# A change to a kernel

A Trainium2 kernel in raw Bass for eight cores. Each change is traced through the code before it is run; then its result is given, and at the end why.

## The inputs

From the reference program:

~~~python
D_MODEL = 1024
BATCH = 32
SEQ = 256
DEPTH = 1
DEC_BATCH = 4
DEC_SEQ = 2048
PAST_LEN = 512
GRID_W = 64
N_HEADS = 8
HEAD_DIM = 64
D_ATT = N_HEADS * HEAD_DIM
N_POOL_GROUPS = 4
POOL_WINDOWS = (2, 4, 8, 16)
D_POOL = 512
POOL_GROUP_DIM = D_POOL // N_POOL_GROUPS
N_BRANCHES = 2
D_IN = D_POOL + 3 * D_ATT + N_BRANCHES * D_MODEL
D_FF = 2816
NA_KH = 8
NA_KW = 16
Q_BLOCK = 128
N_MOD = 9
EPS = 1e-6
NEG = -1e30
kernel_name = "hybrid_pool_natten_macaron_step"
def setup_inputs(seed: int = 0) -> dict:
    key = jax.random.key(seed)
    ks = jax.random.split(key, 32)
    f32 = jnp.float32
    def nrm(k, shape, scale=1.0):
        return jax.random.normal(k, shape, f32) * scale
    def gain(k, shape):
        return 1.0 + 0.1 * jax.random.normal(k, shape, f32)
    D = D_MODEL
    return {
        "x_prompt": nrm(ks[0], (BATCH, SEQ, D)),
        "x_sample": nrm(ks[1], (DEC_BATCH, DEC_SEQ, D)),
        "cache_k": nrm(ks[2], (DEC_BATCH, DEPTH, PAST_LEN, N_HEADS, HEAD_DIM)),
        "cache_v": nrm(ks[3], (DEC_BATCH, DEPTH, PAST_LEN, N_HEADS, HEAD_DIM)),
        "c": nrm(ks[4], (DEC_BATCH, D)),
        "c_ctx": nrm(ks[5], (D,)),
        "w_ada": nrm(ks[6], (DEPTH, D, N_MOD * D), D ** -0.5),
        "b_ada": nrm(ks[7], (DEPTH, N_MOD * D), 0.02),
        "g_ff1": gain(ks[8], (DEPTH, D)),
        "w_ff1_in": nrm(ks[9], (DEPTH, D, 2 * D_FF), D ** -0.5),
        "w_ff1_out": nrm(ks[10], (DEPTH, D_FF, D), D_FF ** -0.5),
        "g_mix": gain(ks[11], (DEPTH, D)),
        "w_in": nrm(ks[12], (DEPTH, D, D_IN), D ** -0.5),
        "q_gain": gain(ks[13], (DEPTH, HEAD_DIM)),
        "k_gain": gain(ks[14], (DEPTH, HEAD_DIM)),
        "w_pool": nrm(ks[15], (DEPTH, N_POOL_GROUPS, POOL_GROUP_DIM, POOL_GROUP_DIM), POOL_GROUP_DIM ** -0.5),
        "pool_scale": gain(ks[16], (DEPTH, D_POOL)),
        "rpb": nrm(ks[17], (DEPTH, N_HEADS, 2 * NA_KH - 1, 2 * NA_KW - 1), 0.1),
        "w_br_pool": nrm(ks[18], (DEPTH, D_POOL, D), D_POOL ** -0.5),
        "w_br_att": nrm(ks[19], (DEPTH, D_ATT, D), D_ATT ** -0.5),
        "w_out": nrm(ks[20], (DEPTH, D, D), D ** -0.5),
        "g_ff2": gain(ks[21], (DEPTH, D)),
        "w_ff2_in": nrm(ks[22], (DEPTH, D, 2 * D_FF), D ** -0.5),
        "w_ff2_out": nrm(ks[23], (DEPTH, D_FF, D), D_FF ** -0.5),
    }
~~~

## The kernel

This version passes the check below. Parts that the changes do not touch are left out, as marked.

~~~python
import contextlib
import numpy as np
import concourse.bass as bass
import concourse.mybir as mybir
from concourse.bass_utils import run_bass_kernel_spmd
F32 = mybir.dt.float32
BF16 = mybir.dt.bfloat16
AF = mybir.ActivationFunctionType
ALU = mybir.AluOpType
D = 1024
DFF = 2816
NJ = DFF // 128
# ... lines 13 to 16 left out
NOWN = NTOK_P + NTOK_S
# ... lines 18 to 25 left out
TT_ALL = [(0, 512, 0), (512, 512, 0), (1024, 512, 1), (1536, 512, 1), (2048, 256, 1)]
# ... lines 27 to 70 left out
class Prog:
# ... lines 72 to 83 left out
    def claim(self, off, nbytes, keys):
        lo, hi = off, off + nbytes
        toks = {}
        keep = []
        for (l, h, rs) in self.regions:
            if l >= hi or h <= lo:
                keep.append((l, h, rs))
                continue
            for r in rs:
                r.dead = True
                for t in ([r.writer] if r.writer is not None else []) + r.readers:
                    if toks.get(t.sem, 0) < t.val:
                        toks[t.sem] = t.val
            if l < lo:
                keep.append((l, lo, rs))
            if h > hi:
                keep.append((hi, h, rs))
        new = []
        for k in keys:
            r = Res()
            r.readers = [Tok(s, v) for s, v in toks.items()]
            self.res[k] = r
            new.append(r)
        keep.append((lo, hi, new))
        self.regions = keep
# ... lines 109 to 119 left out
    def emit(self, eng, fn, reads=(), writes=(), deps=(), inc=True, dma_sem=None):
        toks = [t for t in deps if t is not None]
        for r in list(reads) + list(writes):
            assert not r.dead, "use of a buffer whose memory was given away"
        for r in reads:
            if r.writer is not None:
                toks.append(r.writer)
        for w in writes:
            if w.writer is not None:
                toks.append(w.writer)
            toks.extend(w.readers)
        need = {}
        for t in toks:
            if eng == "pe" and t.sem == "pe":
                continue
            if need.get(t.sem, 0) < t.val:
                need[t.sem] = t.val
        waits = []
        seen = self.seen[eng]
        for s, v in need.items():
            if seen.get(s, 0) >= v:
                continue
            seen[s] = v
            waits.append((s, v))
        if dma_sem is not None:
            self.sem(dma_sem)
            self.cnt[dma_sem] += 16
            tok = Tok(dma_sem, self.cnt[dma_sem])
            incspec = (dma_sem, 16)
        elif inc:
            self.cnt[eng] += 1
            tok = Tok(eng, self.cnt[eng])
            incspec = (eng, 1)
        else:
            tok = Tok(eng, self.cnt[eng] + 1)
            incspec = None
        self.streams[eng].append((waits, fn, incspec))
        for r in reads:
            r.readers.append(tok)
        for w in writes:
            w.writer = tok
            w.readers = []
        return tok
# ... lines 163 to 189 left out
def weave(main, total_main, side, total_side):
    m = s = 0.0
    alive = True
    for cost in main:
        m += cost
        while alive and s * total_main < m * total_side:
            try:
                s += next(side)
            except StopIteration:
                alive = False
    for _ in side:
        pass
def weave_gen(main, total_main, side, total_side):
    m = s = 0.0
    alive = True
    for cost in main:
        m += cost
        yield cost
        while alive and s * total_main < m * total_side:
            try:
                c = next(side)
            except StopIteration:
                alive = False
                break
            s += c
            yield c
    for c in side:
        yield c
# ... lines 218 to 220 left out
class PsumPool:
    def __init__(self, P, banks, name):
        self.P = P
        self.banks = banks
        self.i = 0
        self.name = name
    def next(self):
        b = self.banks[self.i % len(self.banks)]
        self.i += 1
        return b
def build_program():
    nc = bass.Bass("TRN2", target_bir_lowering=False)
    es = contextlib.ExitStack()
    def din(name, shape):
        return nc.dram_tensor(name, list(shape), F32, kind="ExternalInput").ap()
    def dout(name, shape):
        return nc.dram_tensor(name, list(shape), F32, kind="ExternalOutput").ap()
# ... lines 238 to 252 left out
    xs_d = nc.dram_tensor("xspill", [128, 4 * 4096], F32, kind="Internal").ap()
    with es:
        arena_t = es.enter_context(nc.sbuf_tensor("arena", [128, NARENA], F32))
        psum_t = es.enter_context(nc.psum_tensor("ps", [128, 4096], F32))
        P = Prog(nc, es)
        A = Arena(arena_t[:, :], NARENA)
        XT = [A.take(8 * 512 * 4, F32, "p (c t) -> p c t", c=8) for _ in range(4)]
        XN = A.take(8 * NALL * 2, BF16, "p (c t) -> p c t", c=8)
# ... lines 261 to 268 left out
        banks = [P.R("bank", i) for i in range(8)]
        poolA = PsumPool(P, [0, 1, 2, 3], "A")
        poolB = PsumPool(P, [4, 5], "B")
        poolC = PsumPool(P, [6, 7], "C")
# ... lines 273 to 282 left out
        def _wload(u):
            s = u % NSLOT
            src = wts[wsched[u][1], :, :]
            wtok.append(P.emit("pool", lambda e: e.dma_start(out=WR[:, s, :], in_=src),
                               writes=[wslot_res[s]], dma_sem="w%d" % s))
        def _wpump():
            while wstate["next_load"] < len(wsched):
# ... lines 290 to 313 left out
        def plan_ff(which, bi, parts=("ffg", "ffu", "ffd")):
            j0, nj = ff_blocks[bi]
# ... lines 316 to 334 left out
        def plan_win(half, nm):
            for u in range(2):
                plan(("win", half, nm, u), ("win", WCOL[nm] + u))
        def plan_merge(half, jps):
            for jp in jps:
                plan(("g0", half, jp), ("win", 8 + jp))
                plan(("br", half, jp), ("br", jp))
                plan(("g1", half, jp), ("win", 12 + jp))
# ... lines 343 to 352 stand in the diff
        plan_merge(1, [0])
        plan_wo(0)
        plan_merge(1, [1, 2, 3])
        plan_wo(1)
        for bi in range(len(ff_blocks)):
            plan_ff(1, bi)
        def mm(out, lhsT, rhs, start, stop, reads, writes, inc, sgc=False):
            if sgc:
                return P.emit("pe", lambda e: e.matmul(out, lhsT=lhsT, rhs=rhs, start=start, stop=stop,
                                                       skip_group_check=True),
                              reads=reads, writes=writes, inc=inc)
            return P.emit("pe", lambda e: e.matmul(out, lhsT=lhsT, rhs=rhs, start=start, stop=stop),
                          reads=reads, writes=writes, inc=inc)
        def actv(out, in_, func, reads, writes, bias=None, scale=None):
            kw = {}
            if bias is not None:
                kw["bias"] = bias
            if scale is not None:
                kw["scale"] = scale
            return P.emit("act", lambda e: e.activation(out=out, in_=in_, func=func, **kw),
                          reads=reads, writes=writes)
        def vtt(out, in0, in1, op, reads, writes):
            return P.emit("dve", lambda e: e.tensor_tensor(out=out, in0=in0, in1=in1, op=op),
                          reads=reads, writes=writes)
        def vstt(out, in0, scalar, in1, op0, op1, reads, writes):
            return P.emit("dve", lambda e: e.scalar_tensor_tensor(out=out, in0=in0, scalar=scalar, in1=in1,
                                                                   op0=op0, op1=op1),
                          reads=reads, writes=writes)
        def vts(out, in0, s1, op0, reads, writes, s2=None, op1=None):
            if op1 is None:
                return P.emit("dve", lambda e: e.tensor_scalar(out=out, in0=in0, scalar1=s1, scalar2=None, op0=op0),
                              reads=reads, writes=writes)
            return P.emit("dve", lambda e: e.tensor_scalar(out=out, in0=in0, scalar1=s1, scalar2=s2,
                                                            op0=op0, op1=op1), reads=reads, writes=writes)
        def vcopy(out, in_, reads, writes):
            return P.emit("dve", lambda e: e.tensor_copy(out=out, in_=in_), reads=reads, writes=writes)
        def vrecip(out, in_, reads, writes):
            return P.emit("dve", lambda e: e.reciprocal(out=out, in_=in_), reads=reads, writes=writes)
        def vmemset(ap, val, writes):
            return P.emit("dve", lambda e: e.memset(ap, val), writes=writes)
        def sp_dma(out, in_, sem, reads=(), writes=()):
            return P.emit("sp", lambda e: e.dma_start(out=out, in_=in_), reads=reads, writes=writes, dma_sem=sem)
# ... lines 395 to 426 left out
        def load_mix_consts():
            sp_dma(GAINS, gainT[:, :], "gains", writes=[r_gains])
            sp_dma(CST, cst_d[:, :], "const", writes=[r_const])
            P.emit("pool", lambda e: e.dma_start(out=WPOOL, in_=w_pool.rearrange("g c d -> c g d")),
                   writes=[r_wpool], dma_sem="wpool")
            P.emit("pool", lambda e: e.dma_start(out=IDENT, in_=id_d[:, :]), writes=[r_ident], dma_sem="ident")
            vts(QG, GAINS[:, 0:1], 0.125, ALU.mult, [r_gains], [r_mc])
        oX = [0, 16384, 32768, 49152]
        oS = A.off * 4
        oYT = oS + 8192
        oRS = oYT + 8192
        oTB = oRS + 4096
        oF = oTB + 4096
        oXH = oF + 8192
        oG = oXH + 8256
        assert oG + 28672 <= NARENA * 4, (oG + 28672, NARENA * 4)
        def mem(off, nbytes, dtype, pattern=None, **dims):
            assert off % 4 == 0 and nbytes % 4 == 0
            v = arena_t[:, off // 4:(off + nbytes) // 4]
            if dtype == BF16:
                v = v.bitcast(BF16)
            if pattern is not None:
                v = v.rearrange(pattern, **dims)
            return v
        XH = mem(oXH, 8 * NHALO * 4, F32, "p (c t) -> p c t", c=8)
        RS = mem(oRS, 4096, F32, "p (s t) -> p s t", s=2)
        TB = mem(oTB, 4096, F32, "p (s t) -> p s t", s=2)
        HB = mem(oF, 4096, BF16, "p (s j t) -> p s j t", s=2, j=2)
        SIL = mem(oF + 4096, 4096, F32, "p (s t) -> p s t", s=2)
        TMP8 = mem(oG, 16384, F32, "p (s t) -> p s t", s=8)
        def claim_ff():
            P.claim(oF, 4096, [("hb", s, j) for s in range(2) for j in range(2)])
            P.claim(oF + 4096, 4096, [("sil", s) for s in range(2)])
        def claim_x(tt):
            off = oX[tt] if tt < 4 else oXH
            P.claim(off, 16384 if tt < 4 else 8192, [("x", c, tt) for c in range(8)])
        for tt in range(5):
            claim_x(tt)
        claim_ff()
        def claim_rs():
            P.claim(oRS, 4096, [("rs", s) for s in range(2)])
            P.claim(oTB, 4096, [("tb", s) for s in range(2)])
        claim_rs()
        P.claim(oG, 16384, [("tb8", s) for s in range(8)])
        def xview(c, t0, n):
            if t0 < NOWN:
                return XT[t0 // 512][:, c, t0 % 512:t0 % 512 + n]
# ... lines 474 to 478 left out
        def load_x_tile(tt, after=None):
            t0, n, _c = TT_ALL[tt]
            dst = XT[tt] if t0 < NOWN else XH
            src = xin[:, 8 * t0:8 * (t0 + n)].rearrange("p (c t) -> p c t", c=8)
            for c in range(0, 8, 4):
                P.emit("sp", lambda e, c=c: e.dma_start(out=dst[:, c:c + 4, :], in_=src[:, c:c + 4, :]),
                       writes=[rx(cc, t0) for cc in range(c, c + 4)], deps=[after], dma_sem="x%d_%d" % (tt, c))
# ... lines 486 to 490 left out
        def ada_mm(us, acc=None):
            b, blks = acc or (poolC.next(), [])
# ... lines 493 to 520 left out
                         [r_mod, r_gn], [r_der[i]])
            else:
                vts(DER[:, i, :, :], srcv, 0.5, ALU.mult, [r_mod], [r_der[i]])
        def ptt(out, in0, in1, op, reads, writes):
            return P.emit("pool", lambda e: e.tensor_tensor(out=out, in0=in0, in1=in1, op=op),
                          reads=reads, writes=writes)
        def pts(out, in0, s1, reads, writes):
# ... lines 528 to 536 stand in the diff
            return b
        def norm_gen(nidx, tile, part="ab", sq="pa", sc="v", mo="a", mid=None, stat=None, gap=0):
            ib = nidx * 3
            ia = nidx * 3 + 1
            t0, n, cond = tile
            if part in ("a", "ab"):
                for c in range(8):
                    eng = sq[c % len(sq)]
                    xv = xview(c, t0, n)
                    dst = XN[:, c, t0:t0 + n]
                    if eng == "p":
                        ptt(dst, xv, xv, ALU.mult, [rx(c, t0)], [rxn(c, t0)])
                    elif eng == "v":
                        vtt(dst, xv, xv, ALU.mult, [rx(c, t0)], [rxn(c, t0)])
                    else:
                        actv(dst, xv, AF.Square, [rx(c, t0)], [rxn(c, t0)])
                    yield 1
            if part == "a":
# ... lines 555 to 561 stand in the diff
            RS_ = RS[:, s, 0:n]
            for _ in range(gap - 1):
                yield 1
            actv(RS_, bank_ap(b)[:, 0:n], AF.Ln, [banks[b], r_eps], [rr], bias=EPSC, scale=1.0)
            actv(RS_, RS_, AF.Exp, [rr], [rr], scale=-0.5)
            yield 1
            nt = 8 if mid is not None else 2
            TB_ = TMP8 if mid is not None else TB
            tag = "tb8" if mid is not None else "tb"
            def scaled(c):
                f = ptt if sc[c % len(sc)] == "p" else vtt
                f(TB_[:, c % nt, 0:n], xview(c, t0, n), RS_, ALU.mult, [rx(c, t0), rr], [P.R(tag, c % nt)])
            def modulated(c):
                rb = P.R(tag, c % nt)
                if mo[c % len(mo)] == "v":
                    vts(XN[:, c, t0:t0 + n], TB_[:, c % nt, 0:n], DER[:, ia, c, cond:cond + 1], ALU.mult,
                        [rb, r_der[ia], r_der[ib]], [rxn(c, t0)], s2=DER[:, ib, c, cond:cond + 1], op1=ALU.add)
# ... lines 579 to 581 left out
            if mid is not None:
# ... lines 583 to 588 left out
            for c in range(8):
                scaled(c)
                if gap:
# ... lines 592 to 597 left out
            if gap:
                yield 1
                modulated(7)
        def norm_tile(*a, **k):
            run_all(norm_gen(*a, **k))
        silc = [0]
        def ff_GU(G, U, rg, ru, nj, tile, hs, jjs=None):
            t0, n, cond = tile
            for jj in (range(nj) if jjs is None else jjs):
                ba = poolA.next()
                bu = poolA.next()
                for kc in range(8):
                    mm(bank_ap(ba)[:, 0:n], G[:, kc, jj * 128:(jj + 1) * 128], XN[:, kc, t0:t0 + n],
                       kc == 0, kc == 7, [rg, rxn(kc, t0)], [banks[ba]], inc=(kc == 7))
                for kc in range(8):
                    mm(bank_ap(bu)[:, 0:n], U[:, kc, jj * 128:(jj + 1) * 128], XN[:, kc, t0:t0 + n],
                       kc == 0, kc == 7, [ru, rxn(kc, t0)], [banks[bu]], inc=(kc == 7))
                ss = silc[0] % 2
                silc[0] += 1
# ... lines 617 to 626 stand in the diff
                vstt(xview(m, t0, n), bank_ap(by)[:, 0:n], DER[:, ig, m, cond:cond + 1], xview(m, t0, n),
                     ALU.mult, ALU.add, [banks[by], r_der[ig]], [rx(m, t0)])
# ... lines 629 to 641 stand in the diff
                    except StopIteration:
                        side.pop(0)
            if lazy_load is not None:
                _wpump()
                norm_tile(nidx, tiles[0], part="a", sq="va")
                acc = ada_mm(range(0, 4))
                stat0 = norm_stat(tiles[0])
                acc = ada_mm(range(4, 8), acc)
                for ti, u in ((1, 6), (2, 10), (3, 13), (4, 15)):
                    lazy_load(ti, after=wtok[u])
                norm_tile(nidx, tiles[0], part="b", mo="av", stat=stat0, mid=lambda: first_mod(acc))
            nb = len(ff_blocks)
            for bi, (j0, nj) in enumerate(ff_blocks):
                ug, G, rg = wacq(("ffg", which, bi))
                uu, U, ru = wacq(("ffu", which, bi))
                first = bi == 0 and lazy_load is not None
                last = bi == nb - 1
                if not first:
                    ud, Dn, rd = wacq(("ffd", which, bi))
                for step in range(ntt + 1):
                    while side and side[0][0] <= step and not last:
                        pump(1)
                    if step < ntt:
                        ff_GU(G, U, rg, ru, nj, tiles[step], step % 2, jjs=[0])
                        pump(3)
                        if first and step + 1 < ntt:
                            norm_tile(nidx, tiles[step + 1], sq="a" if step == 0 else "pppppppa",
                                      sc="vvvp" if step else "v")
                        if first and step == 1:
                            blk0_hook()
                            ud, Dn, rd = wacq(("ffd", which, bi))
                    for m in range(8):
                        if m == 4 and step < ntt:
                            ff_GU(G, U, rg, ru, nj, tiles[step], step % 2, jjs=range(1, nj))
# ... lines 676 to 683 stand in the diff
                    if step >= 1 and last and tile_done is not None:
                        side.append((step - 1, tile_done(step - 1)))
                wrel(ud)
                if after_block is not None:
                    after_block(bi)
            return side
        out_toks = []
        def out_chunk(m, tile):
            t0, n, cond = tile
# ... lines 693 to 718 stand in the diff
        KNF = mem(oG + 8192, 8192, F32, "p (s t) -> p s t", s=4)
        VST = mem(oG + 16384, 8192, F32, "p (s t) -> p s t", s=4)
        PRC = mem(oG + 24576, 4096, BF16, "p (s h t) -> p s h t", s=2, h=2)
        PRW = mem(oG, 10240, BF16, "p (s h t) -> p s h t", s=2, h=2)
# ... lines 723 to 729 stand in the diff
        def rqt(half, hp, tl0, n):
            return [P.R("qt", half, hp, i) for i in range(tl0 // 128, (tl0 + n + 127) // 128)]
        qcnt = {"q": 0, "k": 0}
        def qk_gen(half, nm, dpool, spool, hooks=()):
            hooks = list(hooks)
            is_k = nm == "k"
            tiles = OWN[half] + ([TT_ALL[4]] if (half == 1 and is_k) else [])
            dst = KT[half] if is_k else QT[half]
            gain = KG if is_k else QG
            want_nk = is_k and half == 0
            us = [wacq(("win", half, nm, u)) for u in range(2)]
            pend = []
            def wres(hp, tl0, n):
                return [P.R("kt", half, hp)] if is_k else rqt(half, hp, tl0, n)
            def finish(item):
                b, q, hp, t0, n = item
                b2 = spool.next()
                mm(bank_ap(b2)[:, 0:n], ONESBLK, SQ[:, q % 2, 0:n], True, True, [P.R("sq", q % 2), r_mc], [banks[b2]],
# ... lines 748 to 753 left out
                out = dst[:, hp, tl0:tl0 + n]
                if want_nk:
# ... lines 756 to 760 left out
                    vcopy(out, KNF[:, ks, 0:n], [rk], wres(hp, tl0, n))
                    out_toks.append(sp_dma(nk_d[:, hp, t0:t0 + n], KNF[:, ks, 0:n], "nk%d" % ks, reads=[rk]))
                else:
                    vstt(out, bank_ap(b)[:, 0:n], gain, RSQ[:, s, 0:n], ALU.mult, ALU.mult,
                         [banks[b], rr, r_mc, r_gains], wres(hp, tl0, n))
            for (t0, n, _c) in tiles:
                for u in range(2):
                    W, rw = us[u][1], us[u][2]
                    for bb in range(2):
                        b = dpool.next()
# ... lines 771 to 775 left out
                        actv(SQ[:, q % 2, 0:n], bank_ap(b)[:, 0:n], AF.Square, [banks[b]], [P.R("sq", q % 2)])
# ... lines 777 to 784 left out
            while pend:
# ... lines 786 to 788 left out
        def v_gen(half, dpool):
            us = [wacq(("win", half, "v", u)) for u in range(2)]
            nt = NKV[half] // 128
            P.emit("dve", lambda e: e.memset(VB[half].rearrange("p i h (t e) -> p (i h t) e", t=2)[:, :, 64:66], 1.0),
                   writes=[P.R("vb", half, i) for i in range(nt)])
            for i in range(nt):
                tk = BASE[half] + i * 128
                b = dpool.next()
                for kc in range(8):
                    mm(bank_ap(b), XN[:, kc, tk:tk + 128], us[kc // 4][1][:, kc % 4, :], kc == 0, kc == 7,
                       [us[kc // 4][2], rxn(kc, tk)], [banks[b]], inc=(kc == 7))
                dst = VB[half][:, i, :, :].rearrange("p h (t d) -> p h t d", t=2)[:, :, :, 0:64]
                rv = P.R("vb", half, i)
                if half == 1:
                    vcopy(dst, bank_ap(b).rearrange("p (h t d) -> p h t d", h=4, t=2), [banks[b]], [rv])
                else:
                    sv = i % 4
                    rs = P.R("vst", sv)
                    actv(VST[:, sv, :], bank_ap(b), AF.Copy, [banks[b]], [rs])
                    vcopy(dst, VST[:, sv, :].rearrange("p (h t d) -> p h t d", h=4, t=2), [rs], [rv])
                    out_toks.append(sp_dma(nv_d[tk:tk + 128, :], VST[:, sv, :], "vst%d" % sv, reads=[rs]))
                yield 1.75
            for uu, _W, _r in us:
                wrel(uu)
        def att_scale(acc, nq, s):
            ab = bank_ap(acc)
            rc, ro = P.R("rc", s), P.R("on", s)
            vrecip(RC[:, s, 0:2 * nq], ab[:, 0:132 * nq].rearrange("p (x e) -> p x e", e=66)[:, :, 64], [banks[acc]], [rc])
            for x in range(2 * nq):
                vts(ON[:, s, x * 64:(x + 1) * 64], ab[:, x * 66:x * 66 + 64], RC[:, s, x:x + 1], ALU.mult,
                    [banks[acc], rc], [ro])
        def att_turn(half, hp, c0, acc, nq, s):
            ab = bank_ap(acc)[:, 264:264 + 128 * nq] if nq == 1 else bank_ap(acc)[:, 0:256]
            for x in range(nq):
                mm(ab[:, x * 128:(x + 1) * 128], ON[:, s, x * 128:(x + 1) * 128], IDENT, x == 0, True,
                   [P.R("on", s), r_ident], [banks[acc]], inc=(x == nq - 1), sgc=True)
            vcopy(QT[half][:, hp, c0:c0 + 128 * nq], ab, [banks[acc]], rqt(half, hp, c0, 128 * nq))
        def ctx_att():
            P.claim(oG + 24576, 4096, [("prc", s) for s in range(2)])
            done = []
            n = 0
            def pv(item):
                hp, sq, s = item
                acc = 2 + s
                ab = bank_ap(acc)
                for qt in range(2):
                    for kt in range(2):
                        for h in range(2):
                            x = 2 * qt + h
                            mm(ab[:, x * 66:x * 66 + 65], PRC[:, s, h, kt * 256 + qt * 128:kt * 256 + qt * 128 + 128],
                               VB[0][:, 2 * sq + kt, hp, h * 66:h * 66 + 65], x == 0 and kt == 0, kt == 1,
                               [P.R("vb", 0, 2 * sq + kt), P.R("prc", s)], [banks[acc]],
                               inc=(kt == 1 and x == 3), sgc=True)
                att_scale(acc, 2, s)
            def turn(item):
                hp, sq, s = item
                att_turn(0, hp, sq * 256, 2 + s, 2, s)
            for sq in range(4):
                for hp in range(4):
                    s = n % 2
                    n += 1
                    for kt in range(2):
                        for h in range(2):
                            pr = slice(h * 64, (h + 1) * 64)
                            mm(bank_ap(h)[:, kt * 256:(kt + 1) * 256], KT[0][pr, hp, sq * 256 + kt * 128:sq * 256 + kt * 128 + 128],
                               QT[0][pr, hp, sq * 256:(sq + 1) * 256], True, True,
                               [P.R("kt", 0, hp)] + rqt(0, hp, sq * 256, 256), [banks[h]], inc=(kt == 1), sgc=True)
                    actv(PRC[:, s, :, :], pair_ap(0, 512), AF.Exp, [banks[0], banks[1]], [P.R("prc", s)])
                    yield 1
                    if done:
                        pv(done[-1])
                    if len(done) > 1:
                        turn(done[-2])
                    done.append((hp, sq, s))
                    yield 1
            turn(done[-2])
            pv(done[-1])
            turn(done[-1])
        def lat_att():
            P.claim(oG, 10240, [("prw", s, g) for s in range(2) for g in range(3)])
            for s in range(2):
                P.claim(oG + 10240 + 6144 * s, 6144, [("ebs", s)])
                P.claim(oG + 22528 + 3072 * s, 3072, [("ebx", s)])
            ents = []
            off = 0
            for hp in range(4):
                for b, bs in EBTYPES:
                    w = len(QTILES[b]) * 256
                    ents.append((hp, b, bs, off, w))
# ... lines 878 to 894 left out
            def pv(item, g):
                hp, b, kl, s = item
# ... lines 897 to 899 left out
                for k in range(4 * g, min(4 * g + 4, nk)):
                    Vs, vt, rv = kl[k][3:6]
                    for h in range(2):
                        mm(ab[:, h * 66:h * 66 + 65], PRW[:, s, h, k * 128:(k + 1) * 128],
                           Vs[:, vt, hp, h * 66:h * 66 + 65], k == 0 and h == 0, k == nk - 1,
# ... lines 905 to 907 left out
            def turn(item):
                hp, b, kl, s = item
                att_turn(1, hp, b * 128, 4 + s, 1, s)
            spair = 0
            for e, (hp, tb, bs, _o, w) in enumerate(ents):
                for bi, b in enumerate(bs):
                    s = n % 2
                    n += 1
                    kl = [(KCT, i * 128, P.R("kct"), VC, i, P.R("vc")) for i in range(4)]
                    for (kind, idx, _d) in QTILES[b]:
                        kcol = idx * 128 if kind == "o" else 1024 + idx * 128
                        vt = idx if kind == "o" else 8 + idx
                        kl.append((KT[1], kcol, P.R("kt", 1, hp), VB[1], vt, P.R("vb", 1, vt)))
                    nk = len(kl)
                    for g in range(3):
# ... lines 923 to 925 left out
                        for k in ks:
                            Ks, kcol, rk = kl[k][0:3]
                            for h in range(2):
                                pr = slice(h * 64, (h + 1) * 64)
                                mm(bank_ap(sb + h)[:, (k - 4 * g) * 128:(k - 4 * g + 1) * 128],
                                   Ks[pr, hp, kcol:kcol + 128], QT[1][pr, hp, b * 128:(b + 1) * 128], True, True,
                                   [rk] + rqt(1, hp, b * 128, 128), [banks[sb + h]], inc=(k == ks[-1]), sgc=True)
# ... lines 933 to 947 left out
                    done.append((hp, b, kl, s))
            turn(done[-2])
            for g in range(3):
                pv(done[-1], g)
            turn(done[-1])
        def pool_setup(half):
# ... lines 954 to 962 stand in the diff
            P.claim(oRS, nb, [("pta",)])
            P.claim(o_tb, nb, [("ptb",)])
            for s, o in enumerate(o_dt):
                P.claim(o, 2048, [("dt", s)])
            f = lambda off: mem(off, nb, F32, "p (s l) -> p s l", s=NS)
            return NS, Ls, LP, f(oXH), f(oRS), f(o_tb), [mem(x, 2048, BF16) for x in o_dt]
        def pool_mix(g, DT, s, dpool):
            for ti in range(2):
                b = dpool.next()
                mm(bank_ap(b), WPOOL[:, g, :], DT[:, ti * 512:(ti + 1) * 512], True, True,
                   [r_wpool, P.R("dt", s)], [banks[b]], inc=True)
                actv(YT[:, g, ti * 512:(ti + 1) * 512], bank_ap(b), AF.Identity, [banks[b], r_gains],
                     [P.R("yt", g)], scale=PSC[:, g:g + 1])
                yield 0.25
        def p_gen(half, dpool, keep=None):
# ... lines 978 to 982 left out
            for g in range(4):
# ... lines 984 to 989 left out
                else:
                    h0 = TT_ALL[4][0]
                    b = dpool.next()
# ... lines 993 to 999 left out
                for ti, (t0, n, _c) in enumerate(OWN[half]):
                    b = dpool.next()
# ... lines 1002 to 1004 left out
                    if half == 1:
                        vcopy(pp[:, 0, 8 + ti * 512:8 + (ti + 1) * 512], bank_ap(b), [banks[b]], [rp])
                    else:
                        vcopy(pp[:, 2 * ti:2 * ti + 2, 8:264], bank_ap(b).rearrange("p (s l) -> p s l", s=2),
# ... lines 1009 to 1037 left out
                (lag if keep is None else keep).append((g, DTs[s], s, dpool))
# ... lines 1039 to 1043 left out
        def merge_gen(half, dpool, jps=range(4)):
            if 0 in jps:
                for j in range(8):
                    P.claim(mrg_off[half][j], 2048, [("mrg", half, j)])
            for jp in jps:
# ... lines 1049 to 1051 left out
                for bb in range(2):
                    j = 2 * jp + bb
                    cs = slice(bb * 128, (bb + 1) * 128)
                    for ti, (t0, n, _c) in enumerate(OWN[half]):
                        tl0 = ti * 512
                        s0 = (mcnt["n"] % 2) * 2
                        mcnt["n"] += 1
                        for x, ug in ((0, u0), (1, u1)):
                            rs = P.R("sg", s0 + x)
                            sg = SG[:, s0 + x, :]
                            b = dpool.next()
# ... lines 1063 to 1067 left out
                            b = dpool.next()
                            for kc in range(4):
                                src = YT if x == 0 else QT[half]
                                rr = [P.R("yt", kc)] if x == 0 else rqt(half, kc, tl0, 512)
                                mm(bank_ap(b), u2[1][:, 4 * x + kc, cs], src[:, kc, tl0:tl0 + 512], kc == 0, kc == 3,
# ... lines 1073 to 1080 left out
        def wo_gen(half, dpool):
            us = [wacq(("wo", half, mu)) for mu in range(4)]
            for ti, (t0, n, cond) in enumerate(OWN[half]):
                for m in range(8):
                    uo = us[m // 2]
                    cs = slice((m % 2) * 128, (m % 2) * 128 + 128)
                    b = dpool.next()
                    for j in range(8):
                        mm(bank_ap(b), uo[1][:, j, cs], MRG[half][j][:, ti * 512:(ti + 1) * 512],
                           j == 0, j == 7, [uo[2], P.R("mrg", half, j)], [banks[b]], inc=(j == 7))
                    vstt(xview(m, t0, 512), bank_ap(b), DER[:, 5, m, cond:cond + 1], xview(m, t0, 512),
                         ALU.mult, ALU.add, [banks[b], r_der[5]], [rx(m, t0)])
                    yield 1.75
            for uo in us:
                wrel(uo[0])
        def chain_gens(*gens):
            for g in gens:
# ... lines 1098 to 1129 stand in the diff
            weave(weave_gen(merge_gen(0, d3), 64.0, p_gen(1, d3, keep=kept), 23.0), 108.0, lat_att(), 96.0)
            x_reload(0)
            x_reload(1)
            d4 = PsumPool(P, [0, 1, 2, 3, 6, 7], "d4")
            for g, dt, s, _d in kept:
                run_all(pool_mix(g, dt, s, d4))
# ... lines 1136 to 1140 left out
            weave(merge_gen(1, d4, [1, 2, 3]), 64.0,
                  chain_gens(norm_gen(2, TT_ALL[0], gap=4), norm_gen(2, TT_ALL[1], gap=4)), 52.0)
            wg = wo_gen(1, d4)
            for _ in range(8):
                next(wg)
            n3 = norm_gen(2, TT_ALL[2], sc="vvvp", gap=4)
            weave(wg, 14.0, n3, 20.0)
            return [(3, norm_gen(2, TT_ALL[3], sc="vvvp", gap=4))]
# ... lines 1149 to 1165 left out
            ada_evict(acc)
            derive(0)
            derive(1)
        def ff1_blk0_hook():
            ada_units(list(range(8, 12)))
            derive(2)
# ... lines 1172 to 1178 stand in the diff
        claim_ff()
        ff_phase(1, 2, TT_OWN, chunk_done=out_chunk, side=tail)
        final_waits = {}
        for t in out_toks:
            final_waits[t.sem] = max(final_waits.get(t.sem, 0), t.val)
        assert wstate["next_acq"] == len(wsched), (wstate["next_acq"], len(wsched))
# ... lines 1185 to 1198 left out
        def _(e):
            P.replay("sp", e, final_waits=list(final_waits.items()))
# ... lines 1201 to 1236 left out
def make_in_maps(inp):
# ... lines 1238 to 1288 left out
    for i in range(NCORES):
# ... lines 1290 to 1295 left out
        xin = np.concatenate([xt[:, :, t0:t0 + n].reshape(128, 8 * n) for t0, n, _c in TT_ALL], axis=1)
# ... lines 1297 to 1317 left out
def kernel(**inputs):
    nc = _get_nc()
    maps = make_in_maps(inputs)
    res = run_bass_kernel_spmd(nc, maps, core_ids=list(range(NCORES)))
    B, S = 32, 256
# ... lines 1323 to 1335 left out
~~~

## The check

Each version is built for the chip and then run in the instruction-level simulator with its race detector on. The run must end, and the outputs must be finite and agree with the reference within bounds. A version can fail by a data race, a semaphore race, a deadlock, NaN or inf, wrong values, a read of memory that it has not written, or a refusal by the build. The simulator fills memory that was never written with NaN and refuses most reads of bytes that still belong to an earlier tile. The race detector takes semaphore waits and drains, with what follows from them, as order. Queue order serves between TensorE's matmuls and transposes, except in the row-tile case below; on another engine it does not order a compute instruction's write after an earlier compute instruction's read, whatever the distance. It also counts as data races, when nothing orders them, two engines on one PSUM bank and 32-partition quadrant, reads included; two matmuls from different row tiles of one tiling mode into one bank and quadrant; and two Pool instructions in which different Q7 cores both read or both write the same 16 partitions, the cores being counted from each operand's start partition. A wait on an engine's compute instruction covers its earlier compute instructions. Most reads of SBUF or PSUM bytes last written under another tensor's name are refused, padding included.

## Change 1, to the kernel above

~~~diff
--- before.py
+++ after.py
@@ -343,10 +343,12 @@
         def plan_wo(half):
             for mu in range(4):
                 plan(("wo", half, mu), ("wo", mu))
-        for nm in ("q", "k", "p", "v"):
+        for nm in ("q", "k", "v"):
             plan_win(0, nm)
-        for nm in ("q", "k", "v"):
-            plan_win(1, nm)
+        plan_win(1, "q")
+        plan_win(0, "p")
+        plan_win(1, "k")
+        plan_win(1, "v")
         plan_merge(0, [0])
         plan_win(1, "p")
         plan_merge(0, [1, 2, 3])
@@ -528,9 +530,9 @@
             return P.emit("pool", lambda e: e.tensor_scalar(out=out, in0=in0, scalar1=s1, scalar2=None, op0=ALU.mult),
                           reads=reads, writes=writes)
         norm_cnt = [0]
-        def norm_stat(tile):
+        def norm_stat(tile, bank=None):
             t0, n, cond = tile
-            b = poolB.next()
+            b = poolB.next() if bank is None else bank
             for c in range(8):
                 mm(bank_ap(b)[:, 0:n], ONES, XN[:, c, t0:t0 + n], c == 0, c == 7,
                    [rxn(c, t0), r_ones], [banks[b]], inc=(c == 7))
@@ -555,7 +557,7 @@
                 return
             for _ in range(gap):
                 yield 1
-            b = stat if stat is not None else norm_stat(tile)
+            b = stat if stat is not None else norm_stat(tile, 4 if gap else None)
             s = norm_cnt[0] % 2
             norm_cnt[0] += 1
             rr = P.R("rs", s)
@@ -617,10 +619,10 @@
                 actv(SIL[:, ss, 0:n], bank_ap(ba)[:, 0:n], AF.Silu, [banks[ba]], [P.R("sil", ss)])
                 vtt(HB[:, hs, jj, 0:n], SIL[:, ss, 0:n], bank_ap(bu)[:, 0:n], ALU.mult,
                     [P.R("sil", ss), banks[bu]], [P.R("hb", hs, jj)])
-        def ff_DN(Dn, rd, nj, tile, hs, ig, ms=range(8), chunk_done=None):
+        def ff_DN(Dn, rd, nj, tile, hs, ig, ms=range(8), chunk_done=None, spare=False):
             t0, n, cond = tile
             for m in ms:
-                by = poolDN.next()
+                by = (poolDN3 if spare else poolDN).next()
                 for jj in range(nj):
                     mm(bank_ap(by)[:, 0:n], Dn[:, jj, m * 128:(m + 1) * 128], HB[:, hs, jj, 0:n],
                        jj == 0, jj == nj - 1, [rd, P.R("hb", hs, jj)], [banks[by]], inc=(jj == nj - 1))
@@ -629,13 +631,14 @@
                 if chunk_done is not None:
                     chunk_done(m, tile)
         poolDN = PsumPool(P, [4, 5, 6, 7], "DN")
+        poolDN3 = PsumPool(P, [5, 6, 7], "DN3")
         def ff_phase(which, nidx, tiles, after_block=None, tile_done=None, side=(), lazy_load=None,
                      blk0_hook=None, chunk_done=None, first_mod=None):
             ig = nidx * 3 + 2
             ntt = len(tiles)
             side = list(side)
             def pump(k):
-                while k > 0 and side:
+                while k > 0 and side and not (lazy_load is not None and side[0][0] > 1):
                     try:
                         next(side[0][1])
                         k -= 1
@@ -676,8 +679,8 @@
                             pump(2)
                         if step >= 1:
                             ff_DN(Dn, rd, nj, tiles[step - 1], (step - 1) % 2, ig, ms=[m],
-                                  chunk_done=chunk_done if last else None)
-                            pump(3 if last else 2)
+                                  chunk_done=chunk_done if last else None, spare=bool(side) or last)
+                            pump(2)
                     if step == ntt:
                         wrel(ug)
                         wrel(uu)
@@ -693,26 +696,28 @@
             tok = sp_dma(yo[:, m, t0:t0 + n], xview(m, t0, n), "yo%d" % m, reads=[rx(m, t0)])
             out_toks.append(tok)
         def x_spill(tt):
-            P.emit("sp", lambda e: e.dma_start(out=xs_d[:, tt * 4096:(tt + 1) * 4096],
-                                               in_=XT[tt].rearrange("p c t -> p (c t)")),
+            src = XT[tt].rearrange("p c t -> p (c t)")
+            P.emit("sp", lambda e: e.dma_start(out=xs_d[:, tt * 4096:(tt + 1) * 4096], in_=src),
                    reads=[P.R("x", c, tt) for c in range(8)], writes=[P.R("xs", tt)], dma_sem="xs%d" % tt)
         def x_reload(tt):
-            claim_x(tt)
-            P.emit("sp", lambda e: e.dma_start(out=XT[tt].rearrange("p c t -> p (c t)"),
-                                               in_=xs_d[:, tt * 4096:(tt + 1) * 4096]),
+            XT[tt] = XT0[tt ^ 2]
+            dst = XT[tt].rearrange("p c t -> p (c t)")
+            P.claim(oX[tt ^ 2], 16384, [("x", c, tt) for c in range(8)])
+            P.emit("sp", lambda e: e.dma_start(out=dst, in_=xs_d[:, tt * 4096:(tt + 1) * 4096]),
                    reads=[P.R("xs", tt)], writes=[P.R("x", c, tt) for c in range(8)], dma_sem="xr%d" % tt)
+        XT0 = list(XT)
         BASE = (0, 1024)
         OWN = (TT_ALL[0:2], TT_ALL[2:4])
         NKV = (1024, 1280)
-        QT = (mem(oX[2], 8192, BF16, "p (h t) -> p h t", h=4), mem(oS, 8192, BF16, "p (h t) -> p h t", h=4))
-        KT = (mem(oX[2] + 8192, 8192, BF16, "p (h t) -> p h t", h=4),
-              mem(oX[0], 10240, BF16, "p (h t) -> p h t", h=4))
-        VB = (mem(oX[3], 8448, BF16, "p (i h f) -> p i h f", i=8, h=4),
-              mem(oX[1], 10560, BF16, "p (i h f) -> p i h f", i=10, h=4))
-        KCT = mem(oX[1] + 11616, 4096, BF16, "p (h t) -> p h t", h=4)
-        VC = mem(oX[0] + 10240, 4224, BF16, "p (i h f) -> p i h f", i=4, h=4)
-        RC = mem(oX[1] + 10560, 32, F32, "p (s c) -> p s c", s=2)
-        ON = mem(oX[1] + 10592, 1024, BF16, "p (s t) -> p s t", s=2)
+        QT = (mem(oX[0], 8192, BF16, "p (h t) -> p h t", h=4), mem(oS, 8192, BF16, "p (h t) -> p h t", h=4))
+        KT = (mem(oX[0] + 8192, 8192, BF16, "p (h t) -> p h t", h=4),
+              mem(oX[2], 10240, BF16, "p (h t) -> p h t", h=4))
+        VB = (mem(oX[1], 8448, BF16, "p (i h f) -> p i h f", i=8, h=4),
+              mem(oX[3], 10560, BF16, "p (i h f) -> p i h f", i=10, h=4))
+        KCT = mem(oX[3] + 11616, 4096, BF16, "p (h t) -> p h t", h=4)
+        VC = mem(oX[2] + 10240, 4224, BF16, "p (i h f) -> p i h f", i=4, h=4)
+        RC = mem(oX[3] + 10560, 32, F32, "p (s c) -> p s c", s=2)
+        ON = mem(oX[3] + 10592, 1024, BF16, "p (s t) -> p s t", s=2)
         YT = mem(oYT, 8192, BF16, "p (g t) -> p g t", g=4)
         SQ = mem(oG, 2048, BF16, "p (s t) -> p s t", s=2)
         RSQ = mem(oG + 2048, 6144, F32, "p (s t) -> p s t", s=3)
@@ -723,7 +728,7 @@
         EBS = [mem(oG + 10240 + 6144 * s, 6144, F32) for s in range(2)]
         EBX = [mem(oG + 22528 + 3072 * s, 3072, BF16) for s in range(2)]
         SG = mem(oF, 8192, F32, "p (s t) -> p s t", s=4)
-        mrg_off = ([oX[2] + 8192 + 2048 * j for j in range(4)] + [oX[3] + 2048 * j for j in range(4)],
+        mrg_off = ([oX[0] + 8192 + 2048 * j for j in range(4)] + [oX[1] + 2048 * j for j in range(4)],
                    [oG + 2048 * j for j in range(8)])
         MRG = [[mem(o, 2048, BF16) for o in offs] for offs in mrg_off]
         QTILES = qb_tiles()
@@ -954,9 +959,9 @@
             NS, Ls = (4, 256) if half == 0 else (1, 1024)
             LP = Ls + 16
             nb = NS * LP * 4
-            o_tb = oF if half == 0 else oX[3] + 8192
+            o_tb = oF if half == 0 else oX[1] + 8192
             if half == 0:
-                o_dt = [oX[3] + 8448, oX[3] + 10496]
+                o_dt = [oX[1] + 8448, oX[1] + 10496]
             else:
                 o_dt = [oXH + nb, oXH + nb + 2048, o_tb + nb, oRS + nb]
             P.claim(oXH, nb, [("pp",)])
@@ -1098,32 +1103,32 @@
                 for c in g:
                     yield c
         def mixer(left):
-            while left and left[0][0] <= 2:
+            while left and left[0][0] < 2:
                 run_all(left.pop(0)[1])
             side = chain_gens(*[g for _t, g in left])
             P.claim(oYT, 8192, [("yt", g) for g in range(4)])
             P.claim(oS, 8192, [("qt", 1, hp, i) for hp in range(4) for i in range(8)])
-            P.claim(oX[2], 8192, [("qt", 0, hp, i) for hp in range(4) for i in range(8)])
-            P.claim(oX[2] + 8192, 8192, [("kt", 0, hp) for hp in range(4)])
+            P.claim(oX[0], 8192, [("qt", 0, hp, i) for hp in range(4) for i in range(8)])
+            P.claim(oX[0] + 8192, 8192, [("kt", 0, hp) for hp in range(4)])
+            P.claim(oX[1], 8448, [("vb", 0, i) for i in range(8)])
             P.claim(oG, 2048, [("sq", s) for s in range(2)])
             P.claim(oG + 2048, 6144, [("rsq", s) for s in range(3)])
             P.claim(oG + 8192, 8192, [("knf", s) for s in range(4)])
             P.claim(oG + 16384, 8192, [("vst", s) for s in range(4)])
-            d1, s1 = PsumPool(P, [0, 1, 2, 3, 4, 5], "d1"), PsumPool(P, [6, 7], "s1")
-            weave(qk_gen(0, "q", d1, s1), 16.0, side, 40.0)
-            P.claim(oX[3], 8448, [("vb", 0, i) for i in range(8)])
-            P.claim(oX[1] + 11616, 4096, [("kct",)])
-            P.claim(oX[0], 10240, [("kt", 1, hp) for hp in range(4)])
-            P.claim(oX[0] + 10240, 4224, [("vc",)])
-            P.claim(oX[1], 10560, [("vb", 1, i) for i in range(10)])
-            P.claim(oX[1] + 10560, 32, [("rc", s) for s in range(2)])
-            P.claim(oX[1] + 10592, 1024, [("on", s) for s in range(2)])
-            weave(chain_gens(qk_gen(0, "k", d1, s1), v_gen(0, d1)), 30.0, p_gen(0, d1), 21.0)
+            d1, s1 = PsumPool(P, [0, 1, 2, 3], "d1"), PsumPool(P, [6, 7], "s1")
+            weave(chain_gens(qk_gen(0, "q", d1, s1), qk_gen(0, "k", d1, s1), v_gen(0, d1)), 46.0, side, 78.0)
+            P.claim(oX[2], 10240, [("kt", 1, hp) for hp in range(4)])
+            P.claim(oX[2] + 10240, 4224, [("vc",)])
+            P.claim(oX[3], 10560, [("vb", 1, i) for i in range(10)])
+            P.claim(oX[3] + 10560, 32, [("rc", s) for s in range(2)])
+            P.claim(oX[3] + 10592, 1024, [("on", s) for s in range(2)])
+            P.claim(oX[3] + 11616, 4096, [("kct",)])
             P.emit("pool", lambda e: e.dma_start(out=VC.rearrange("p i h f -> p (i h f)"), in_=cv_d[:, :]),
                    writes=[P.R("vc")], dma_sem="vcl")
             P.emit("pool", lambda e: e.dma_start(out=KCT, in_=ck_d[:, :, :]), writes=[P.R("kct")], dma_sem="kcl")
-            d2, s2 = PsumPool(P, [4, 5, 6], "d2"), PsumPool(P, [7], "s2")
-            weave(chain_gens(qk_gen(1, "q", d2, s2), qk_gen(1, "k", d2, s2), v_gen(1, d2)), 54.0, ctx_att(), 32.0)
+            d2, s2 = PsumPool(P, [4, 5], "d2"), PsumPool(P, [7], "s2")
+            weave(weave_gen(chain_gens(qk_gen(1, "q", d2, s2), qk_gen(1, "k", d2, s2), v_gen(1, d2)), 54.0,
+                            p_gen(0, PsumPool(P, [6], "d2p")), 21.0), 75.0, ctx_att(), 32.0)
             P.claim(oF, 8192, [("sg", s) for s in range(4)])
             d3 = PsumPool(P, [6, 7], "d3")
             kept = []
@@ -1172,7 +1177,9 @@
         def ff1_tile_done(ti):
             if ti < 4:
                 x_spill(ti)
-            return norm_gen(1, TT_ALL[ti], sc="vvvp", gap=4)
+            if ti < 2:
+                return norm_gen(1, TT_ALL[ti], sq="pppa", sc="vvvp", gap=4)
+            return norm_gen(1, TT_ALL[ti], sq="p", sc="vvvp", mo="av", gap=4)
         left = ff_phase(0, 0, TT_ALL, after_block=ff1_after_block, tile_done=ff1_tile_done,
                         lazy_load=load_x_tile, blk0_hook=ff1_blk0_hook, first_mod=first_mod)
         tail = mixer(left)
~~~

### Trace

1. The hunks in diff order:
 - Plan: half 0 is q, k, v, then q1, p0, k1, v1.
 - `norm_stat` and `norm_gen`: gapped norms use bank 4.
 - `ff_DN`: `poolDN3` = banks 5, 6, 7 when `spare`.
 - `ff_phase`: the pump refuses `side[0][0] > 1` when `lazy_load` is set; the last block pumps 2.
 - `x_spill`/`x_reload`: views are bound eagerly; tile tt reloads into `oX[tt ^ 2]`; new `XT0`.
 - QT0, KT0, VB0, MRG[0], DT and the half-1 `o_tb` move to oX[0]/oX[1]; KT1, VB1, KCT, VC, RC and ON move to oX[2]/oX[3].
 - Mixer: new claims, d1 = 0-3, s1 = 6,7, d2 = 4,5, s2 = 7, d2p = 6; p_gen(0) moves to the second weave.
 - `ff1_tile_done`: new engine strings.

2. Weight order. The first weave acquires q0, k0, v0 in chain order, and its side holds only norms. In the second, `weave_gen` yields the first cost of `qk_gen(1,"q")`, by which q1 units 0 and 1 are taken. Since 0 < m*21, p_gen(0) starts next, long before k1. Could p take its second unit late, after k1? Its opening lines are left out. However, half 1 has the same shape: p1 is planned between merge jp 0 and jp 1, and at m = 16 of 64 p_gen(1) has spent only about 5.75 of 23. Both p1 units must be taken before jp 1 is acquired, in the version that passes, so p acquires early. The order q1, p0, k1, v1 matches.

3. p0's second unit, at i+1, stays held while v1 at i+4, i+5 is acquired. NSLOT is left out. In the kept half-1 weave p1's second unit is still held while jp 2 is acquired, whose units lie four to six indices above it. So a span of six fits.

4. Bank 4. `b = stat if stat is not None else norm_stat(tile, 4 if gap else None)` holds the sum over three yields before the Ln. Who else may write bank 4 meanwhile?
 - ff1, last block: poolA is 0-3 and DN takes 5, 6, 7 because `last` is true. Left-over norms of tiles 0/1 finish in the mixer through `run_all`. Ada work in between uses poolC, 6,7.
 - First mixer weave: d1 = 0-3, s1 = 6,7, norm = 4. Disjoint.
 - Merge 1 and wo 1: d4 = 0-3, 6, 7. Disjoint.
 - ff2: the norm of tile 3 stays in `side` until its StopIteration, and `bool(side)` selects 5-7 for all that time. Afterwards bank 4 returns to DN; the norm's Ln is a recorded reader of `banks[4]`, so the first DN matmul there waits.
 The held sum is safe.

5. Pump guard. `while side and side[0][0] <= step and not last: pump(1)` would spin for ever at build if pump refused. Refusal needs `lazy_load` set, so ff1 only. There `side` starts empty and is appended to only when `last`. ff2 passes `lazy_load=None`, so its tail (3, norm) is pumped before `ff_GU` of tile 3. No endless loop.

6. Left-over norms. In ff1, tiles 0 and 1 may be pumped, tiles 2-4 never start. The mixer runs `left[0][0] < 2` to the end, then claims oX[0] and oX[1]. Does the side still read x of tiles 0/1? It contains tiles 2, 3, 4, which read XT[2], XT[3] and XH and write their XN columns. `qk_gen(0,...)` and `v_gen(0)` read XN 0..1023 only. oX[2]/oX[3] are claimed after the weave, whose tail `for _ in side: pass` drains all norms. `claim` collects each old writer and reader, the spill DMAs included, as waits. XH, RS and TB are given away only by p_gen(0)'s `pool_setup`, now in the second weave, also after the norms.

7. Bytes in the new places. oX[0]: QT0 0-8192, KT0 8192-16384. oX[1]: VB0 0-8448, DT0 8448-10496 and 10496-12544. oX[2]: KT1 0-10240, VC 10240-14464. oX[3]: VB1 0-10560, RC to 10592, ON to 11616, KCT 11616-15712. Nothing overlaps. Half-1 pool: nb = 1040*4 = 4160, so o_tb is oX[1] 8192-12352 and its DT ends at 14400, above MRG[0]'s second part at 0-8192. That scratch covers only VB0's tail and DT0, both finished with the second weave.

8. Second weave banks. ctx_att uses 0, 1 and acc 2, 3; d2 4, 5; s2 7; p 6. d2 shrinks from three banks to two: can a pending QK product be overwritten? An item keeps bank b until `finish`, which forms the sum, the scale and the final read in one call. `SQ[:, q % 2]` has two slots, and the Square of item q is emitted right behind its product, so item q-2 must already be finished for the passing version to be correct. The five unseen lines between `dpool.next()` and the Square fit the kc loop and the q counter. Thus at most item q-1 is alive, in the other bank, since `next` alternates. The pend queue drains before v_gen. The exact pend lines are left out, but the printed slot count supports two banks.

9. p_gen(0) on a single bank. `pool_mix` issues its matmul and its activation before yielding. For half 0 the product is followed by the `vcopy` into pp with three lines of matmul code between. One bank is therefore reused only after evacuation is emitted, and `banks[6]` gives the wait. YT is written in this weave and read first in merge 0, after it. pp, pta and ptb lie in oXH, oRS and oF; oF becomes `sg` only after the weave.

10. Swapped x. `XT[tt] = XT0[tt ^ 2]` alters what `xview` returns. Could a delayed lambda pick up the new view? `x_spill` now binds `src` first, `x_reload` binds `dst`, and vtt, vstt, actv, mm and sp_dma receive views as arguments evaluated at the call. `load_x_tile` binds `dst` as well. Tiles 0/1 reload into oX[2]/oX[3] after lat_att, the last reader of KT1, VB1, VC, KCT. The kept DTs sit in oX[1], oXH and oRS, untouched by those two reloads. MRG[0] in oX[0]/oX[1] is read by wo(0), which updates tiles 0/1 in oX[2]/oX[3]. Reloads of tiles 2/3 fall in lines left out; the layout is an exact exchange of the two pairs, so their old point suits the new one.

11. Engines. `sq="p"` squares on Pool from SBUF to SBUF; the Trainium skill (GPSIMD Engine Reference) warns that consecutive Pool instructions are no barrier between cores, but `emit` skips same-engine waits only for "pe", so Pool dependencies get waits. `mo="av"` and `sc="vvvp"` are index strings of a known form; no Pool operand is in PSUM.

12. Deadlock and semaphores. Every wait points at a token of an instruction emitted earlier, and the kc groups with `inc=False` close without a yield inside. Moving work between weaves keeps that total order. The DMA semaphores xs, xr, vcl and kcl keep one user per name in the printed lines.

13. Weighing. No fault was found. The riskiest new access is the two-bank QK product pool in the second weave; the two-slot `SQ[:, q % 2]` together with the undivided `finish` closes it. Next is the tile exchange, closed by `src = XT[tt].rearrange(...)` bound early and by `P.claim(oX[tt ^ 2], ...)`. What remains open is only the left-out lines. The forecast is a pass.

Verdict before the run: it passes the check (chance of passing: 88 in 100).

### Result

The version passed the check. It also gave the right result on a Trainium2 chip.

## Why change 1 passed

A near version produced NaN or inf:

~~~text
NonfiniteError: dt.float32@ps_set+2560:[[4096, 128], [1, 512]]_acted has 32867 nan elements, 50.15106201171875%
~~~

From that version to this one (the hunks that bear on the fault; one other is left out):

~~~diff
--- before.py
+++ after.py
@@ -531,7 +531,7 @@
                           reads=reads, writes=writes)
         norm_cnt = [0]
-        def norm_stat(tile):
+        def norm_stat(tile, bank=None):
             t0, n, cond = tile
-            b = poolB.next()
+            b = poolB.next() if bank is None else bank
             for c in range(8):
                 mm(bank_ap(b)[:, 0:n], ONES, XN[:, c, t0:t0 + n], c == 0, c == 7,
@@ -558,5 +558,5 @@
             for _ in range(gap):
                 yield 1
-            b = stat if stat is not None else norm_stat(tile)
+            b = stat if stat is not None else norm_stat(tile, 4 if gap else None)
             s = norm_cnt[0] % 2
             norm_cnt[0] += 1
@@ -620,8 +620,8 @@
                 vtt(HB[:, hs, jj, 0:n], SIL[:, ss, 0:n], bank_ap(bu)[:, 0:n], ALU.mult,
                     [P.R("sil", ss), banks[bu]], [P.R("hb", hs, jj)])
-        def ff_DN(Dn, rd, nj, tile, hs, ig, ms=range(8), chunk_done=None):
+        def ff_DN(Dn, rd, nj, tile, hs, ig, ms=range(8), chunk_done=None, spare=False):
             t0, n, cond = tile
             for m in ms:
-                by = poolDN.next()
+                by = (poolDN3 if spare else poolDN).next()
                 for jj in range(nj):
                     mm(bank_ap(by)[:, 0:n], Dn[:, jj, m * 128:(m + 1) * 128], HB[:, hs, jj, 0:n],
@@ -632,4 +632,5 @@
                     chunk_done(m, tile)
         poolDN = PsumPool(P, [4, 5, 6, 7], "DN")
+        poolDN3 = PsumPool(P, [5, 6, 7], "DN3")
         def ff_phase(which, nidx, tiles, after_block=None, tile_done=None, side=(), lazy_load=None,
                      blk0_hook=None, chunk_done=None, first_mod=None):
@@ -679,5 +680,5 @@
                         if step >= 1:
                             ff_DN(Dn, rd, nj, tiles[step - 1], (step - 1) % 2, ig, ms=[m],
-                                  chunk_done=chunk_done if last else None)
+                                  chunk_done=chunk_done if last else None, spare=bool(side) or last)
                             pump(2)
                     if step == ntt:
~~~

Most fragile is the norm's sum, held in PSUM over three yields before its `Ln`. `emit` orders a write only against accesses already emitted, and it skips a wait of "pe" on "pe", so a matmul put into that bank meanwhile does not wait for the `Ln` and destroys the sum. That rule is the kernel's own code.

The near version shows it. Offset 2560 of 512-element banks is bank 5, and 32867 of 65536 values are NaN, as `Ln` gives on signed products. Counting the printed `poolB` calls, five ungapped norms come first, so the first gapped one takes bank 5. In the last ff1 block, at step 2, three nexts follow the first `ff_GU`, two follow each of m = 0 to 3, and the pump at m = 4 makes numbers 12 and 13, the sum. `ff_DN` for m = 4 and 5 then takes banks 4 and 5, and next 16, the `Ln`, comes after. The message names no pair, so this one is likely.

Now `norm_stat(tile, 4 if gap else None)` puts the held sum in bank 4, and `spare=bool(side) or last` keeps down-projections on 5, 6, 7 in the last block and while `side` is not empty. The kernel before the change pumped 3: for this same norm, the sum at m = 3 and `Ln` at m = 4 had no `ff_DN` between them, protection by count alone.

The trace in hindsight. The forecast was right. Step 4 decided it: it asked who may write bank 4 between sum and `Ln`, and closed ff1, the mixer and ff2 with the printed pools. Step 13 ranked the two-bank QK pool as riskiest, whereas the near run's message points at the held sum. Steps 2, 3, 8 and 10 leaned on left-out lines: the early acquisition of p, the slot span, the pend queue and the later reloads. The pass settles these for the simulator, and the reported chip run gave the right result.

To carry over. When a change alters how many generator steps run between matmuls, list every pool that can hand out a bank whose result is held over a yield before its reader is emitted. Dependency tracking by emission order does not protect such a bank.
